# A change to a kernel

A Trainium2 kernel in raw Bass. Each change is traced through the code before it is run; then its result is given, and at the end why.

## The inputs

From the reference program:

~~~python
D_MODEL = 1024
BATCH = 1
SEQ = 256
DEPTH = 2
N_EVEN = (DEPTH + 1) // 2
N_ODD = DEPTH // 2
N_Q_HEADS = 8
N_KV_HEADS = 2
HEAD_DIM = 64
Q_GROUP = N_Q_HEADS // N_KV_HEADS
WINDOW = 128
ATTN_BLOCK = 128
ALIBI_MAX = 8.0
CONV_WIDTH_B = D_MODEL // 2
CONV_GROUPS_B = 8
CONV_K_B = 3
Q_DIM = N_Q_HEADS * HEAD_DIM
KV_DIM = N_KV_HEADS * HEAD_DIM
EVEN_IN = Q_DIM + 2 * KV_DIM + 3 * CONV_WIDTH_B
EVEN_MIX = Q_DIM + CONV_WIDTH_B
EVEN_SPLITS = (Q_DIM, Q_DIM + KV_DIM, Q_DIM + 2 * KV_DIM, Q_DIM + 2 * KV_DIM + CONV_WIDTH_B, Q_DIM + 2 * KV_DIM + 2 * CONV_WIDTH_B)
LRU_WIDTH = D_MODEL
LRU_HEADS = 8
LRU_HEAD_DIM = LRU_WIDTH // LRU_HEADS
CONV_K_C = 4
LRU_C = 8.0
D_FF = (D_MODEL * 7) // 2
N_EXPERTS = 8
TOP_K = 2
MOE_BLOCK = 128
NORM_EPS = 1e-6
NEG_INF = -1e30
ROPE_THETA = 10000.0
Q_BLOCK = 128
BIG = 1e9
NSA_HEADS = 8
NSA_KV_GROUPS = 2
NSA_HEADS_PER_GROUP = NSA_HEADS // NSA_KV_GROUPS
CMP_BLOCK = 32
CMP_STRIDE = 16
CMP_HIDDEN = 256
SLC_BLOCK = 64
SLC_TOPK = 16
def setup_inputs(seed=0):
    out = dict(first_inputs(seed))
    for name, value in second_inputs(seed + 1).items():
        if name != "x":
            out[name + "_2"] = value
    return out
def setup_inputs(seed=0):
    import zlib
    import numpy as np
    out = dict(_drawn_inputs(seed))
    spreads = {}
    factors = {'hy_q_gain': 6.118,
     'hy_k_gain': 2.854,
     'rg_gate_a_b': 50.456,
     'rg_gate_x_b': 28.748,
     'cmp_pos_k_2': 32.298,
     'cmp_pos_v_2': 3.238,
     'diff_lk1_2': 5.555,
     'diff_lk2_2': 8.0,
     'sgu_norm_2': 7.964,
     'b_merge_2': 8.0,
     'hy_sinks': 8.0,
     'diff_subln_2': 2.954}
    for name, (base, spread) in spreads.items():
        noise = np.random.default_rng([zlib.crc32(name.encode()), seed]).standard_normal(out[name].shape)
        drawn = base * np.exp(spread * noise) if base else spread * noise
        out[name] = __import__('jax').numpy.asarray(drawn.astype(out[name].dtype))
    for name, factor in factors.items():
        out[name] = (out[name] * factor).astype(out[name].dtype)
    return out
~~~

## The kernel

This version passes the check below. Parts that the changes do not touch are left out, as marked.

~~~python
import math
from contextlib import ExitStack
import numpy as np
import concourse.bass as bass
from concourse import mybir
F32 = mybir.dt.float32
I32 = mybir.dt.int32
U32 = mybir.dt.uint32
ACT = mybir.ActivationFunctionType
ALU = mybir.AluOpType
AX = mybir.AxisListType
P = 128
D = 1024
KT = D // P
T = 256
# ... lines 16 to 19 left out
SLOTS = 6
# ... lines 21 to 24 left out
CAP = 84
# ... lines 26 to 76 left out
def fused_two_blocks(nc, ins, out):
# ... lines 78 to 80 left out
    with ExitStack() as ctx:
# ... lines 82 to 84 left out
        def sem(name):
            if name not in sems:
                sems[name] = ctx.enter_context(nc.semaphore(name))
            return sems[name]
        X = sb("x_res", [P, TT_, D])
        hT = sb("h_feat", [P, KT, T])
        ring = sb("weight_ring", [P, SLOTS, SLOTW])
        PJ = sb("proj", [P, 7680])
        ST = sb("stage", [P, 5120])
        TT = sb("heads_feat", [P, 6144])
        SG = sb("merge_gates", [P, 6144])
        GT = sb("gelu_tmp", [P, 2048])
        SC = sb("scores", [P, 2, 4, T])
# ... lines 98 to 108 left out
        router_w = sb("router_w", [P, KT, NEXP])
        gates = sb("moe_gates", [P, TT_, NEXP])
        wga = sb("nsa_gate_w", [P, KT, 24])
        GA = sb("nsa_gates", [P, TT_, 24])
        posr = sb("cmp_pos_rows", [32, 2, P])
        posT = sb("cmp_pos_cols", [P, 2, 32])
        cmp_sum = sb("cmp_sum", [P, 64])
        w2k = sb("cmp_w2k", [P, 2, 2, HD])
        w2v = sb("cmp_w2v", [P, 2, HD])
        hid = sb("cmp_hidden", [P, 2, 2, 2 * NCMP])
        hidv = sb("cmp_hidden_rep", [P, 2, 2, 4, 32])
# ... lines 120 to 125 stand in the diff
            SG[:, i * SLOTW:(i + 1) * SLOTW] for i in range(3)] + [PJ[:, 1536 + i * SLOTW:1536 + (i + 1) * SLOTW] for i in range(3)]
        GM = TT[:, 0:NEXP * T]
        hcur = TT[:, 2048:2048 + KT * CAP].rearrange("p (k c) -> p k c", k=KT)
        gcur = TT[:, 3072:3072 + T]
        ycur = TT[:, 4096:4096 + D]
        yfeat = TT[:, 5120:5120 + KT * CAP].rearrange("p (d c) -> p d c", d=KT)
        rank = small[:, 360:376].rearrange("p (t e) -> p t e", t=TT_)
        picked = small[:, 376:392].rearrange("p (t e) -> p t e", t=TT_)
        count8 = small[:, 392:400]
        iotac = PJ[:, 1408:1408 + CAP]
        tri = TT[:, 3328:3328 + P]
# ... lines 137 to 142 left out
        HB = SC[:, 0, :, :].rearrange("p (a f) t -> p a f t", a=2)
# ... lines 144 to 146 left out
        TH = GT[:, 0:1024].rearrange("p (a n) -> p a n", a=2)
        THS = GT[:, 0:4 * CAP]
        AAS = GT[:, 1024:1024 + 4 * CAP]
        AA = GT[:, 1024:2048].rearrange("p (a n) -> p a n", a=2)
# ... lines 151 to 155 left out
        SGv = SG[:, :].rearrange("p (n t) -> p n t", t=T)
        PJ2 = PJ[:, :].rearrange("p (t c) -> p t c", t=TT_)
# ... lines 158 to 160 left out
        QKV = PJ[:, 0:1536].rearrange("p (t c) -> p t c", t=TT_)
        HYC = PJ[:, 1536:1536 + 3072].rearrange("p (n t) -> p n t", t=T)
        HYX = PJ[:, 4608:4608 + 4 * 258].rearrange("p (n t) -> p n t", t=258)
        BM = SG[:, 0:2048].rearrange("p (h s) -> p h s", h=8)
        RY = PJ[:, 0:2048].rearrange("p (n t) -> p n t", t=T)
        RX = PJ[:, 2048:2048 + 8 * 259].rearrange("p (n t) -> p n t", t=259)
        RC = PJ[:, 4608:4608 + 2048].rearrange("p (n t) -> p n t", t=T)
# ... lines 168 to 229 left out
        norm_powers = [i for i, n in enumerate(POWER_ORDER) if n == "norm"]
# ... lines 231 to 252 left out
        def w_slot(q):
            return ring[:, q % SLOTS, :]
# ... lines 255 to 264 left out
        def _(sp):
            def load(q, src, shape=None, ecount=None):
                if ecount is not None or q >= SLOTS:
                    sp.wait_ge(sem("slots_used"), q - SLOTS + 1 + (0 if ecount is None else ecount))
# ... lines 269 to 271 left out
                sp.dma_start(dst, src).then_inc(sem(f"slot_in{q % SLOTS}"), 16)
# ... lines 273 to 282 left out
            def experts(wg, wu, wd):
# ... lines 284 to 288 left out
                def step(e, s, x, held_step=False):
                    for j in range(2):
                        load(q0 + j, columns_of(wg, e, s, j), 4, x)
                    for j in range(2):
                        if not (held_step and 2 + j == HELD_SLOT):
                            load(q0 + 2 + j, columns_of(wu, e, s, j), 4, x)
                    for j in range(2):
                        load(q0 + 4 + j, rows_of(e, s, j), 2, x)
# ... lines 297 to 307 left out
            def ffn(name, wg, wu, wd, steps):
                q0 = SLOT[name]
                def expert(e):
                    ec = 0
                    def step(s, b, x):
                        load(b, up(wg, e, s), KT, x)
                        load(b + 1, up(wu, e, s), KT, x)
                        load(b + 2, down(wd, e, s - 1, steps), 2, x)
# ... lines 316 to 324 left out
            def overflow(wg, wu, wd, steps):
                def put(q, src, k, extra, wait):
                    if wait:
                        sp.wait_ge(sem("slots_used_over"), q - SLOTS + 1 + extra)
                    sp.dma_start(w_slot(q).rearrange("p (k n) -> p k n", k=k), src).then_inc(
                        sem(f"slot_in_over{q % SLOTS}"), 16)
                sp.wait_ge(sem("slots_used"), SLOT["in0"])
                with sp.Fori(0, NEXP) as e:
# ... lines 333 to 336 left out
                    def step(s, b, x):
                        put(b, up(wg, e, s), KT, x, b >= SLOTS)
                        put(b + 1, up(wu, e, s), KT, x, b + 1 >= SLOTS)
                        put(b + 2, down(wd, e, s - 1, steps), 2, x, b + 2 >= SLOTS)
# ... lines 341 to 355 left out
            sp.wait_ge(sem("slots_used"), SLOT["ffn0"] + 1)
# ... lines 357 to 390 left out
        def _(pool):
# ... lines 392 to 424 left out
            def held_to_ring():
                q = SLOT["moe"] + HELD_STEP * SLOTS + HELD_SLOT
                for e in range(NEXP):
                    pool.wait_ge(sem(f"held_in{e}"), 16)
                    pool.wait_ge(sem("slots_used"), q + e * MOE_SLOTS - SLOTS + 1)
                    pool.tensor_copy(w_slot(q), held[e]).then_inc(sem(f"slot_in{q % SLOTS}"), 16)
# ... lines 431 to 487 left out
        def _(pe):
            n_act, n_dve, n_slot = [0], [0], [0]
            def act_job(emit, slot_job=False):
# ... lines 491 to 493 left out
                emit(ps[:, n % 2, :]).then_inc(sem("slots_used" if slot_job else "act_full"), 1)
                n_act[0] += 1
            def dve_job(emit, slot_job=False):
                n = n_dve[0]
                if n >= 2:
                    pe.wait_ge(sem("dve_drained"), n - 1)
                emit(ps[:, 2 + n % 2, :]).then_inc(sem("slots_used" if slot_job else "dve_full"), 1)
                n_dve[0] += 1
            def slot():
                q = n_slot[0]
                pe.wait_ge(sem(f"slot_in{q % SLOTS}"), 16 * (q // SLOTS + 1))
                n_slot[0] += 1
                return w_slot(q)
# ... lines 507 to 514 left out
            def paired(out_, lhs, rhs, start, stop):
                for c in (0, 64):
                    mm = pe.matmul(out_[c:c + 64], lhs[:, c:c + 64], rhs, start=start, stop=stop)
                return mm
            def token_major(lhs, w, n=COLS, kt=KT):
                def emit(bank):
                    for t in range(TT_):
                        for k in range(kt):
                            mm = (paired if n < P else pe.matmul)(bank[:, t * n:(t + 1) * n], lhs(k, t), w[:, k, :],
# ... lines 524 to 534 left out
            def h_tok(k, t):
                return hT[:, k, t * P:(t + 1) * P]
            def h_all(k):
                return hT[:, k, :]
# ... lines 539 to 548 left out
            def h_of(i):
                def part(k, t, first):
                    if first and k % 4 == 0:
                        pe.wait_ge(sem("dve_drained"), JOB[f"norm{i}"] + 2 * t + k // 4 + 1)
# ... lines 553 to 565 left out
            def start_stage(i, half):
                h, n = h_of(i), n_act[0]
                banks = [ps[:, (n + j) % 2, :] for j in range(2)]
# ... lines 569 to 576 left out
                half(h, w[0], banks[0], 1, True).then_inc(sem("slots_used"), 1)
                half(h, w[1], banks[1], 1, False).then_inc(sem("slots_used"), 1)
                n_act[0] += 2
            def out_stage(lhs, by_feature=False):
                ws = []
                def out_cols(t, c):
                    return ps[:, 4 + 2 * t + c // 2, (c % 2) * COLS:(c % 2 + 1) * COLS]
                if by_feature:
                    ws = [slot().rearrange("p (k n) -> p k n", k=KT) for c in range(4)]
                    for k in range(KT):
                        for c in range(4):
                            mm = pe.matmul(out_cols(0, c), lhs(k, 0, c == 0), ws[c][:, k, :],
                                           start=(k == 0 and c % 2 == 0), stop=(k == KT - 1), skip_group_check=True)
                    mm.then_inc(sem("y_first_full"), 1)
                for t in range(1 if by_feature else 0, TT_):
                    for c in range(4):
                        if t == 0:
                            ws.append(slot().rearrange("p (k n) -> p k n", k=KT))
                        for k in range(KT):
                            mm = pe.matmul(out_cols(t, c), lhs(k, t, c == 0), ws[c][:, k, :],
                                           start=(k == 0), stop=(k == KT - 1))
                        if t == 1:
# ... lines 599 to 605 stand in the diff
            def gate_up(q, s, rounds, wait, rhs=hT, n=T, over=""):
                for b in range(2):
                    w = landed(q + b, rounds, over).rearrange("p (k n) -> p k n", k=KT)
                    if b == 0 and wait is not None:
                        pe.wait_ge(sem("hidden_ready" + over), wait)
                    bank = ps[:, 2 * (s % 2) + b, :]
                    for m in range(2):
                        for k in range(KT):
# ... lines 614 to 619 stand in the diff
                for f in range(2):
                    for t in range(TT_):
                        for h in range(2):
                            mm = pe.matmul(ps[:, 4 + 2 * t + h, :], HB[:, s % 2, f, t * P:(t + 1) * P],
                                           w[:, f, h * 512:(h + 1) * 512],
                                           start=(start and f == 0), stop=(stop and f == 1))
                mm.then_inc(sem("slots_used" + over), 1)
            def down_last(q, s):
                qs = (q, q + 1)
                w = []
                for t in range(TT_):
                    for j in range(2):
                        if t == 0:
                            w.append(landed(qs[j], 0).rearrange("p (f n) -> p f n", f=2))
                            pe.wait_ge(sem("hidden_ready"), steps_done[0] + s + j + 1)
                        for f in range(2):
                            for h in range(2):
                                mm = pe.matmul(ps[:, 4 + 2 * t + h, :], HB[:, (s + j) % 2, f, t * P:(t + 1) * P],
                                               w[j][:, f, h * 512:(h + 1) * 512], start=False, stop=(j == 1 and f == 1))
                        if t == 1:
                            mm.then_inc(sem("slots_used"), 1)
                        elif j == 1:
                            mm.then_inc(sem("y_first_full"), 1)
            def ffn(name, steps, after):
                q0 = SLOT[name]
                assert q0 == n_slot[0]
                a0, y0 = steps_done[0], experts_done[0]
                pe.wait_ge(sem("act_drained"), n_act[0])
                h = h_of(after)
                norm(after, 0)
                w = [landed(q0, 0).rearrange("p (k n) -> p k n", k=KT)]
                feature_half(h, w[0], ps[:, 0, :], 0, True)
                norm(after, 1)
                w.append(landed(q0 + 1, 0).rearrange("p (k n) -> p k n", k=KT))
                feature_half(h, w[1], ps[:, 1, :], 0, False)
                for b in range(2):
                    feature_half(h, w[b], ps[:, b, :], 1, b == 0).then_inc(sem("slots_used"), 1)
                gate_up(q0 + 2, 1, 0, a0 if a0 else None)
# ... lines 658 to 675 stand in the diff
                assert q0 == n_slot[0]
                pe.wait_ge(sem("act_drained"), n_act[0])
                pe.wait_ge(sem("dve_drained"), n_dve[0])
                def columns_by_tokens(b, banks, n, e):
                    for j in range(2):
                        w = landed(q0 + b + j, n).rearrange("p (k n) -> p k n", k=4)
                        if j == 0 and len(banks) == 1:
                            pe.wait_ge(sem("gate_sums_read"), n + 1)
                        elif len(banks) == 1:
                            pe.wait_ge(sem("tokens_ready"), e * 2 + 2)
# ... lines 686 to 688 left out
                        for m in range(4):
                            out_ = ps[:, banks[m // each], m % each * CAP:(m % each + 1) * CAP]
                            for k in range(4):
                                for c in (0, 64):
                                    mm = pe.matmul(out_[c:c + 64], w[:, k, m * P + c:m * P + c + 64],
                                                   hcur[:, 4 * j + k, :], start=(j == 0 and m % each == 0 and k == 0),
                                                   stop=(j == 1 and k == 3), skip_group_check=True)
                            if len(banks) == 2 and j == 1 and m == 1:
                                mm.then_inc(sem("up_half_full"), 1)
                        mm.then_inc(sem("slots_used"), 1)
                def down_wide(b, n):
                    for j in range(2):
                        w = landed(q0 + b + j, n).rearrange("p (f n) -> p f n", f=2)
                        pe.wait_ge(sem("expert_hidden"), n * 2 + 2 + j)
                        for f in range(2):
                            for d in range(KT):
                                for c in (0, 64):
                                    mm = pe.matmul(ps[c:c + 64, 4 + d // 4, (d % 4) * CAP:(d % 4 + 1) * CAP],
                                                   w[:, f, d * P + c:d * P + c + 64], HBS[:, 2 * j + f, :],
                                                   start=False, stop=(j == 1 and f == 1), skip_group_check=True)
                        mm.then_inc(sem("slots_used"), 1)
                def gather(e):
                    pe.wait_ge(sem("selection_ready"), e + 1)
                    for k in range(KT):
                        for t in range(TT_):
                            for c in (0, 64):
                                mm = pe.matmul(ps[c:c + 64, k // 4, k % 4 * CAP:(k % 4 + 1) * CAP],
                                               XN[:, t, k * P + c:k * P + c + 64], selcur[:, t, :],
                                               start=(k % 4 == 0 and t == 0), stop=(t == 1), skip_group_check=True)
                        if k % 4 == 3:
                            mm.then_inc(sem("gathered"), 1)
                def gate_matrices():
                    pe.wait_ge(sem("selection_gates_ready"), 1)
                    for e in range(NEXP):
                        b = (2, 3, 6, 7)[e // 2]
                        for t in range(TT_):
                            mm = pe.transpose(ps[0:CAP, b, (e % 2) * T + t * P:(e % 2) * T + (t + 1) * P], SELG[:, t, e, :],
# ... lines 726 to 728 left out
                def step(n, e):
                    columns_by_tokens(0, (0,), n, e)
                    columns_by_tokens(2, (1, 2), n, e)
                    down_wide(4, n)
                def turn(e):
                    pe.wait_ge(sem("expert_out_copied"), e + 1)
                    pe.wait_ge(sem("scatter_added"), e * 2 + 2)
                    for d in range(KT):
                        mm = pe.transpose(ps[0:CAP, 6 + d // 4, (d % 4) * P:(d % 4 + 1) * P], yfeat[:, d, :], ident[:, :])
                    mm.then_inc(sem("expert_out_turned"), 1)
                def scatter(t, e):
# ... lines 740 to 743 left out
                    for h in range(2):
                        mm = pe.matmul(ps[:, (6, 2)[t] + h, :], gcur[0:CAP, t * P:(t + 1) * P],
# ... lines 746 to 750 left out
                with pe.Fori(0, STEPS_M) as i:
                    step(i, 0)
                gate_matrices()
                with pe.Fori(0, NEXP - 1) as e:
# ... lines 755 to 761 left out
                    with pe.Fori(0, STEPS_M) as i:
                        step(e * STEPS_M + i + STEPS_M, e + 1)
# ... lines 764 to 769 left out
                experts_done[0] += 1
            def overflow(steps):
                o = "_over"
                with pe.Fori(0, NEXP) as e:
                    es, ea = e * (3 * steps // SLOTS), e * steps
                    pe.wait_ge(sem("ffn_out_over"), e + 1)
                    gate_up(0, 0, es, None, over=o)
                    gate_up(2, 1, es, None, over=o)
                    down(4, 0, es, ea + 1, True, False, o)
                    with pe.Fori(0, (steps - 2) // 2) as i:
                        for j in range(2):
                            s = 2 + j
                            x = ea + i * 2
                            gate_up(3 * s - 1, s, es + i, s - 1 + x, over=o)
                            down(3 * s + 1, s - 1, es + i, s + x, False, False, o)
                    down(3 * steps - 1, steps - 1, es, steps + ea, False, True, o)
            def ffn_drained():
                pe.wait_ge(sem("hidden_ready"), steps_done[0])
# ... lines 788 to 855 left out
            pe.wait_ge(sem("dve_drained"), JOB["hy_pv_end"])
# ... lines 857 to 889 left out
            pe.wait_ge(sem("dve_drained"), JOB["norm3"] + 2)
            router(0)
            norm(3, 1, 1)
            pe.wait_ge(sem("dve_drained"), JOB["norm3_end"])
# ... lines 894 to 896 left out
            def ranks(bank):
                pe.matmul(bank[:, 0:16], tri, picked.rearrange("p t e -> p (t e)"), start=True, stop=False,
                          skip_group_check=True)
# ... lines 900 to 910 left out
            for l in range(L2):
# ... lines 912 to 938 left out
                def emit(bank):
                    for k in range(8):
                        for j in range(4):
# ... lines 942 to 944 left out
                            if k == 7 and j < 3:
                                mm.then_inc(sem("slots_used"), 1)
# ... lines 947 to 1026 left out
                def meanwhile(i):
                    fill(FILL["units"][i + 1])
                    if i == TURN_AT:
                        pe.wait_ge(sem("nsa_ready"), 4 * (l + 1))
                        pe.wait_ge(sem("dve_drained"), sgu_done)
# ... lines 1032 to 1035 left out
                for n, i in enumerate(BRANCH_ORDER):
# ... lines 1037 to 1053 left out
        def _(act):
            n_job = [0]
            n_full = [0]
            def drain(move, q=None):
                n = n_job[0]
# ... lines 1059 to 1061 left out
                else:
                    act.wait_ge(sem("slots_used"), q + 1)
                move(ps[:, n % 2, :]).then_inc(sem("act_drained"), 1)
                n_job[0] += 1
            def copy(out_, in_):
                return act.activation(out_, in_, ACT.Copy)
            norms = [0]
            def sum_squares(t):
                act.activation(GT[:, 0:D], X[:, t, :], ACT.Square, accum_out=ssq[:, t:t + 1]).then_inc(
                    sem("sum_squares"), 1)
                act.wait_ge(sem("sum_squares"), 2 * norms[0] + t + 1)
            def norm(first_sem, first, second_sem, second):
                act.wait_ge(sem(first_sem), first)
                sum_squares(0)
                act.wait_ge(sem("rstd_ready"), norm_powers[2 * norms[0]] + 1)
                act.activation(XN[:, 0, :], X[:, 0, :], ACT.Copy, scale=rstd[:, 0:1]).then_inc(sem("xn_ready"), 1)
# ... lines 1078 to 1084 stand in the diff
                    act.wait_ge(sem("gate_ready" + over), ready)
                act.activation(TH[:, s % 2, :], ps[:, 2 * (s % 2), 0:n], ACT.Tanh, scale=0.5).then_inc(
                    sem("tanh_ready" + over), 1)
            def ffn(name, steps):
# ... lines 1089 to 1101 stand in the diff
                    act.memzero(ps[:, 4:6, 0:4 * CAP]).then_inc(sem("expert_sums_clear"), 1)
                def steps(e):
                    with act.Fori(0, STEPS_M) as i:
                        n = e * STEPS_M + i
                        act.wait_ge(sem("slots_used"), q0 + 2 + n * 6)
                        act.wait_ge(sem("gate_sums_read"), n + 1)
                        act.activation(THS, ps[:, 0, 0:4 * CAP], ACT.Tanh, scale=0.5).then_inc(sem("gate_tanh"), 1)
                def sums_out(e):
                    act.wait_ge(sem("slots_used"), q0 + MOE_SLOTS + e * MOE_SLOTS)
                    act.activation(yfeat, ps[:, 4:6, 0:4 * CAP].rearrange("p a (d c) -> p a d c", d=4),
                                   ACT.Copy).then_inc(sem("expert_out_copied"), 1)
                def rows_out(e):
                    act.wait_ge(sem("expert_out_turned"), e + 1)
                    act.activation(ycur[0:CAP, :], ps[0:CAP, 6:8, :].rearrange("p a b -> p (a b)"),
# ... lines 1116 to 1119 left out
                for j in range(2):
                    act.wait_ge(sem("gate_matrices_full"), j + 1)
                    act.activation(GM[0:CAP, 4 * j * T:4 * (j + 1) * T],
                                   ps[0:CAP, (2, 6)[j]:(4, 8)[j], :].rearrange("p a b -> p (a b)"), ACT.Copy).then_inc(
                        sem("gate_matrices_copied"), 1)
                with act.Fori(0, NEXP - 1) as e:
# ... lines 1126 to 1132 left out
            def overflow(steps):
                o = "_over"
                with act.Fori(0, NEXP) as e:
                    es, ea = e * (3 * steps), e * steps
                    act.wait_ge(sem("ffn_out_over"), e + 1)
                    step(0, 0 + es, None, over=o)
                    step(1, 2 + es, None, over=o)
                    with act.Fori(0, (steps - 2) // 2) as i:
                        for j in range(2):
                            s = 2 + j
                            step(s, 3 * s - 1 + es + i * 6, s - 1 + ea + i * 2, over=o)
            units = [0]
            def attention(kinds, sinks=False, between=None):
# ... lines 1146 to 1161 left out
                for i, (kd, t, g) in enumerate(todo):
                    u = u0 + i
                    for j in range(t + 1):
                        if u >= 2 and j == 0:
                            act.wait_ge(sem("dve_full"), pv_full[u - 2])
                        drain(lambda bank: copy(PT[:, u % 2, j * 512:(j + 1) * 512], bank))
# ... lines 1168 to 1174 left out
            drain(lambda bank: copy(COL[:, 0:na], bank[:, 0:na]))
            def hy_in(i):
                c = HY_ORDER[i]
                if i < 3:
                    drain(lambda bank: copy(QKV[:, :, c * COLS:(c + 1) * COLS],
                                            bank.rearrange("p (t n) -> p t n", t=2)), SLOT["hy_in"] + i)
                else:
                    drain(lambda bank: copy(HYC[:, 2 * (c - 3):2 * (c - 3) + 2, :],
# ... lines 1183 to 1185 left out
            drain(lambda bank: copy(COL[:, P:P + nb], bank[:, 0:nb]))
            act.wait_ge(sem("act_drained"), JOB["params_b_end"])
            act.activation(HCOL[:, 0:na], COL[:, 0:na], ACT.Copy, scale=0.5).then_inc(sem("half_cols"), 1)
            act.activation(HCOL[:, P:P + nb], COL[:, P:P + nb], ACT.Copy, scale=0.5).then_inc(sem("half_cols"), 1)
            act.wait_ge(sem("half_cols"), 2)
            for j in range(3):
                drain(lambda bank: copy(TTv[:, 2 * j:2 * j + 2, :], bank.rearrange("p (m n) -> p m n", m=2)))
            attention(1, True, lambda i: hy_in({-1: 7, 2: 8}[i]) if i in (-1, 2) else None)
            for j in range(2):
                drain(lambda bank: copy(TTv[:, 8 + 2 * j:10 + 2 * j, :], bank.rearrange("p (m n) -> p m n", m=2)))
# ... lines 1196 to 1200 left out
            def x_part(c):
                drain(lambda bank: copy(RX[:, 2 * c:2 * c + 2, 3:259], bank.rearrange("p (m n) -> p m n", m=2)),
                      SLOT["rg_x"] + c)
            def y_part(c):
                def move(bank):
                    copy(PJ[:, 512 * c:512 * c + 512], bank)
                    return act.activation(RG[:, 512 * c:512 * c + 512], bank, ACT.Square, scale=math.sqrt(0.044715))
                drain(move, SLOT["rg_y"] + c)
            def y_tanh(c):
                act.wait_ge(sem("rg_gelu_in"), c + 1)
                g = RG[:, 512 * c:512 * c + 512]
                act.activation(g, g, ACT.Tanh, scale=GELU_C).then_inc(sem("rg_gelu_tanh"), 1)
            TR = SG[:, 0:2048].rearrange("p (h t) -> p h t", h=8)
            TI = SG[:, 2048:4096].rearrange("p (h t) -> p h t", h=8)
            TA = SG[:, 4096:6144].rearrange("p (h t) -> p h t", h=8)
            def gate_part(h):
                def gates_of(bank):
                    act.activation(TR[:, h, :], bank[:, 0:T], ACT.Tanh, scale=0.5, bias=half("rg_gate_a_b", h))
# ... lines 1219 to 1222 left out
                act.wait_ge(sem("act_drained"), n_job[0])
# ... lines 1224 to 1249 left out
            for l in range(L2):
# ... lines 1251 to 1265 left out
                def inputs(c, q):
                    drain(lambda bank: copy(PJ2[:, :, c * COLS:(c + 1) * COLS],
# ... lines 1268 to 1273 left out
                def fill(count):
                    for _ in range(count):
                        c = filled[0] - N_Z
                        def move(bank):
                            for m in range(2):
                                x = act.activation(SGv[:, 2 * c + m, :], bank[:, m * T:(m + 1) * T], ACT.Tanh,
                                                   scale=0.5, bias=half("b_merge_2", 24 * l + 2 * c + m))
                            return x
                        if c < 0:
                            def z_part(bank, i=filled[0]):
                                z = bank.rearrange("p (t n) -> p t n", t=2)
                                copy(PJ2[:, :, 2816 + COLS * i:2816 + COLS * (i + 1)], z)
                                return act.activation(GZ[:, :, COLS * i:COLS * (i + 1)], z, ACT.Square,
                                                      scale=math.sqrt(0.044715))
# ... lines 1288 to 1291 left out
                drain(lambda bank: copy(posT[:, :, :], bank[:, 0:64].rearrange("p (i j) -> p i j", i=2)))
                for j in range(12):
                    drain(lambda bank: copy(TTv[:, 2 * j:2 * j + 2, :], bank.rearrange("p (m n) -> p m n", m=2)))
# ... lines 1295 to 1298 left out
                drain(lambda bank: copy(CR, bank[:, 0:COLS]), SLOT[f"cmp{l}"] + 3)
                def hidden(bank):
                    v = bank[:, 0:2 * 64].rearrange("p (m i g n) -> p m i g n", m=2, i=2, g=2)
                    for i in range(2):
                        x = copy(hid[:, i, :, :].rearrange("p m (g n) -> p m g n", g=2), v[:, :, i, :, 0:NCMP])
# ... lines 1304 to 1306 left out
                act.activation(GT[:, 256:376], GT[:, 256:376], ACT.Tanh, scale=GELU_C).then_inc(sem("cmp_gelu_tanh"), 1)
                fill(FILL["gelu"])
                drain(lambda bank: copy(SWT[:, :, :], bank.rearrange("p (g s) -> p g s", g=4)))
                drain(lambda bank: copy(kcT[:, :], bank[:, 0:30]))
                def diag(bank):
                    for g in range(2):
                        for h in range(4):
                            x = copy(VB[32 * h:32 * h + 32, g, h, :], bank[32 * h:32 * h + 32, g * HD:(g + 1) * HD])
# ... lines 1315 to 1319 left out
                act.activation(GZ, GZ, ACT.Tanh, scale=GELU_C).then_inc(sem("sgu_gelu_tanh"), 1)
                fill(FILL["softmax"])
                for i in range(4):
                    drain(lambda bank: copy(PT[:, 0, i * P:(i + 1) * P], bank[:, 0:P]))
# ... lines 1324 to 1328 left out
                def turned(j):
                    drain(lambda bank: copy(TTv[:, 2 * j:2 * j + 2, :], bank.rearrange("p (m n) -> p m n", m=2)))
# ... lines 1331 to 1340 left out
                if l == L2 - 1:
                    act.dma_start(SG[:, 0:D], ins["final_norm_2"].partition_broadcast(P)).then_inc(sem("final_gain_in"), 16)
# ... lines 1343 to 1348 left out
        def _(dve):
            n_job = [0]
            links = [0]
            def link(ins_):
                links[0] += 1
                ins_.then_inc(sem("dve_linked"), 1)
                dve.wait_ge(sem("dve_linked"), links[0])
            n_full = [0]
            def drain(move, q=None, extra=None):
                n = n_job[0]
                if q is None:
                    n_full[0] += 1
                    dve.wait_ge(sem("dve_full"), n_full[0])
                else:
                    dve.wait_ge(sem("slots_used"), q + 1)
                if extra is not None:
                    extra(ps[:, 2 + n % 2, :])
                move(ps[:, 2 + n % 2, :]).then_inc(sem("dve_drained"), 1)
                n_job[0] += 1
            norms, powers = [0], [0]
            def tt(o, a, b, op):
                return dve.tensor_tensor(o, a, b, op)
            def stt(o, a, s, b, op0, op1):
                return dve.scalar_tensor_tensor(out=o, in0=a, scalar=s, in1=b, op0=op0, op1=op1)
            def power(out_, sums, n, name, eps=EPS):
                dve.tensor_scalar(out_, sums, 1.0 / n, eps, ALU.mult, ALU.add).then_inc(sem("ms_ready"), 1)
# ... lines 1375 to 1381 left out
            def norm(gain, second=None, between=None):
                def turned(t):
                    for j in range(2):
                        g = COL[:, gain + 4 * j:gain + 4 * j + 4].unsqueeze(2).to_broadcast([P, 4, P])
                        drain(lambda bank: tt(hT[:, 4 * j:4 * j + 4, t * P:(t + 1) * P],
# ... lines 1387 to 1400 left out
            firsts, outs = [0], [0]
            def y_half(t, scale):
                return stt(X[:, t, :], ps[:, 4 + 2 * t:6 + 2 * t, :].rearrange("p a b -> p (a b)"), scale, X[:, t, :],
                           ALU.mult, ALU.add)
            def first_half(scale):
                firsts[0] += 1
                dve.wait_ge(sem("y_first_full"), firsts[0])
                y_half(0, scale).then_inc(sem("x_first_ready"), 1)
            def out_stage(scale, name, gain, between=None):
                first_half(scale)
                def second():
# ... lines 1412 to 1418 stand in the diff
                stt(AA[:, p, :], TH[:, p, :], 1.0, ps[:, 2 * p, 0:n], ALU.add, ALU.mult).then_inc(
                    sem("gate_ready" + over), 1)
                dve.wait_ge(sem("gate_ready" + over), done + 1)
                dve.wait_ge(sem("slots_used" + over), q + 2)
                h = HB[:, p, :, :].rearrange("p f t -> p (f t)")
                tt(h, AA[:, p, :], ps[:, 2 * p + 1, 0:n], ALU.mult).then_inc(sem("hidden_ready" + over), 1)
            def flush(gate, name, done):
                for t in range(TT_):
                    r = y_half(t, gate(t))
                r.then_inc(sem(name), 1)
# ... lines 1429 to 1443 stand in the diff
                    dve.wait_ge(sem("slots_used"), q0 + 3 * steps)
                    y_half(1, 0.5).then_inc(sem("ffn_out"), 1)
                return second
            def moe(meanwhile):
                q0 = SLOT["moe"]
                for name in ("scatter_added", "gate_sums_read", "expert_hidden"):
                    dve.engine_nop().then_inc(sem(name), 1)
                hidden = HBS.rearrange("p f c -> p (f c)")
                def added(t, e):
                    dve.wait_ge(sem("scatter_full"), e * 2 + t + 1)
                    y = ps[:, (6, 2)[t]:(8, 4)[t], :].rearrange("p a b -> p (a b)")
# ... lines 1455 to 1460 left out
                def tokens(e):
                    g0 = at["norm_ffn"] + 8
                    for b in range(2):
                        dve.wait_ge(sem("gathered"), e * 2 + b + 1)
                        tt(hcur[:, 4 * b:4 * b + 4, :], ps[:, b, 0:4 * CAP].rearrange("p (k c) -> p k c", k=4),
                               COL[:, g0 + 4 * b:g0 + 4 * b + 4].unsqueeze(2).to_broadcast([P, 4, CAP]),
                           ALU.mult).then_inc(sem("tokens_ready"), 1)
                def steps(e):
                    with dve.Fori(0, STEPS_M) as i:
# ... lines 1470 to 1472 left out
                        stt(AAS, THS, 1.0, ps[:, 0, 0:4 * CAP], ALU.add, ALU.mult).then_inc(sem("gate_sums_read"), 1)
                        dve.wait_ge(sem("gate_sums_read"), n + 2)
                        dve.wait_ge(sem("up_half_full"), n + 1)
                        tt(hidden[:, 0:2 * CAP], AAS[:, 0:2 * CAP], ps[:, 1, 0:2 * CAP], ALU.mult).then_inc(
                            sem("expert_hidden"), 1)
                        dve.wait_ge(sem("slots_used"), q0 + 4 + n * 6)
                        tt(hidden[:, 2 * CAP:4 * CAP], AAS[:, 2 * CAP:4 * CAP], ps[:, 2, 0:2 * CAP],
# ... lines 1480 to 1495 left out
                with dve.Fori(0, NEXP - 1) as e:
# ... lines 1497 to 1502 left out
                outs_done[0] += 1
                added(1, NEXP).then_inc(sem("ffn_out"), 1)
                dve.wait_ge(sem("ffn_out"), outs_done[0])
                dve.wait_ge(sem("scatter_added"), 2 * NEXP + 2)
            def overflow(steps):
# ... lines 1508 to 1512 left out
                with dve.Fori(0, NEXP) as e:
                    es, ea = e * (3 * steps), e * steps
                    step(0, 0 + es, 0 + ea, over=o)
                    step(1, 2 + es, 1 + ea, over=o)
                    with dve.Fori(0, (steps - 2) // 2) as i:
                        for j in range(2):
                            s = 2 + j
                            step(s, 3 * s - 1 + es + i * 6, s + ea + i * 2, over=o)
# ... lines 1521 to 1523 left out
            def attention(kinds, mask_of, finish, sinks=False):
                u0 = units[0]
                todo = [(kd, t, g) for kd in range(kinds) for t in range(TT_) for g in range(2)]
                def masked(i):
# ... lines 1528 to 1535 left out
                    stt(s, ps[:, 4 + 2 * b:6 + 2 * b, :].rearrange("p a (c n) -> p (a c) n", c=2)[:, :, 0:nk],
# ... lines 1537 to 1539 left out
                    if sinks:
# ... lines 1541 to 1543 left out
                        link(tt(sks[:, b, :].rearrange("p (r c) -> p r c", r=2), sk, mv, ALU.subtract))
# ... lines 1545 to 1547 left out
                for i, (kd, t, g) in enumerate(todo):
# ... lines 1549 to 1660 left out
            def gelu_of(i):
                y, g = PJ[:, i * 512:(i + 1) * 512], RG[:, i * 512:(i + 1) * 512]
                dve.wait_ge(sem("act_drained"), JOB["rg_mix"] + RG_ORDER.index(f"y{i}") + 1)
                stt(g, g, 1.0, y, ALU.add, ALU.mult).then_inc(sem("rg_gelu_in"), 1)
# ... lines 1665 to 1704 left out
            def top_two(t):
                drain(lambda bank: dve.tensor_copy(lg[:, t, :], bank[:, 0:NEXP]))
                dve.wait_ge(sem("dve_drained"), n_job[0])
# ... lines 1708 to 1717 left out
            tt(e2, top8[:, :, 1], top8[:, :, 0], ALU.subtract).then_inc(sem("moe_gate_arg"), 1)
            def gate_weights():
# ... lines 1720 to 1729 left out
                dve.wait_ge(sem("dve_drained"), n_job[0])
                dve.tensor_scalar(over_i[:, :], over_f, float(CAP), None, ALU.is_gt).then_inc(sem("overflow_known"), 1)
            drain(lambda bank: dve.tensor_copy(small[:, 360:376], bank[:, 0:16]))
            dve.wait_ge(sem("dve_drained"), n_job[0])
# ... lines 1734 to 1746 left out
            for l in range(L2):
# ... lines 1748 to 1826 left out
                dve.wait_ge(sem("dve_drained"), n_job[0])
                link(dve.tensor_reduce(cmx, pc, AX.X, ALU.max))
                tt(pc, pc, cmx.unsqueeze(3).to_broadcast([P, 2, 8, NCMP]), ALU.subtract).then_inc(sem("cmp_shifted"), 1)
                z = PJ2[:, :, 2816:3840]
                dve.wait_ge(sem("act_drained"), JOB[f"fill_gelu{l}_end"])
                stt(GZ, GZ, 1.0, z, ALU.add, ALU.mult).then_inc(sem("sgu_gelu_in"), 1)
# ... lines 1833 to 1841 left out
                stt(z, GZ, 1.0, z, ALU.add, ALU.mult).then_inc(sem("sgu_z_ready"), 1)
# ... lines 1843 to 1846 left out
                dve.wait_ge(sem("dve_drained"), n_job[0])
# ... lines 1848 to 1851 left out
                for t in range(TT_):
                    stt(v[:, t, :], v[:, t, :], vrs[:, t, 0:1], sgn_row, ALU.mult, ALU.mult).then_inc(
# ... lines 1854 to 1861 left out
                def finish(kd, t, g, b):
                    if kd < 2:
# ... lines 1864 to 1868 left out
                        dve.wait_ge(sem("dve_drained"), n_job[0])
# ... lines 1870 to 1880 left out
                    dve.wait_ge(sem("dve_drained"), n_job[0])
# ... lines 1882 to 1894 left out
                for n, i in enumerate(BRANCH_ORDER):
# ... lines 1896 to 1899 left out
                    for c in range(4):
# ... lines 1901 to 1903 left out
                        drain(lambda bank: stt(tmp, g, 1.0, bank.rearrange("p (m t) -> p m t", m=2), ALU.add, ALU.mult),
                              SLOT[f"branch{l}"] + 2 * n + c // 2 if c % 2 else None)
                        dve.wait_ge(sem("dve_drained"), n_job[0])
# ... lines 1907 to 1912 left out
            for t in range(TT_):
# ... lines 1914 to 1917 left out
                stt(XN[:, t, :], X[:, t, :], rstd[:, t:t + 1], SG[:, 0:D], ALU.mult, ALU.mult).then_inc(sem("y_ready"), 1)
# ... lines 1919 to 1943 left out
~~~

## The check

Each version is built for the chip and then run in the instruction-level simulator with its race detector on. The run must end, and the outputs must be finite and agree with the reference within bounds. A version can fail by a data race, a semaphore race, a deadlock, NaN or inf, wrong values, a read of memory that it has not written, or a refusal by the build. The simulator fills memory that was never written with NaN and refuses most reads of bytes that still belong to an earlier tile. The race detector takes semaphore waits and drains, with what follows from them, as order. Queue order serves between TensorE's matmuls and transposes, except in the row-tile case below; on another engine it does not order a compute instruction's write after an earlier compute instruction's read, whatever the distance. It also counts as data races, when nothing orders them, two engines on one PSUM bank and 32-partition quadrant, reads included; two matmuls from different row tiles of one tiling mode into one bank and quadrant; and two Pool instructions in which different Q7 cores both read or both write the same 16 partitions, the cores being counted from each operand's start partition. A wait on an engine's compute instruction covers its earlier compute instructions. Most reads of SBUF or PSUM bytes last written under another tensor's name are refused, padding included.

## Change 1, to the kernel above

~~~diff
--- before.py
+++ after.py
@@ -120,6 +120,10 @@
         kcT = sb("cmp_keys", [P, 2 * NCMP])
         VB = sb("cmp_values_diag", [P, 2, 4, HD])
         ps = ctx.enter_context(nc.psum_tensor("ps", [P, 8, 512], F32))
+        WS = PJ[:, 0:4096].rearrange("p (b m k n) -> p b m k n", b=2, m=4, k=4)
+        HS = PJ[:, 4096:6144].rearrange("p (m k n) -> p m k n", m=4, k=4)
+        PR = (PJ[:, 6144:7680], SG[:, 0:1536])
+        GU = SG[:, 1536:2560].rearrange("p (b c) -> p b c", b=2)
         selcur = TT[:, 2720:2720 + TT_ * CAP].rearrange("p (t c) -> p t c", t=TT_)
         SELG = PJ[:, 0:TT_ * NEXP * CAP].rearrange("p (t e c) -> p t e c", t=TT_, e=NEXP)
         held = [PT[:, :, :].rearrange("p a n -> p (a n)"), ST[:, 2048:4096]] + [
@@ -599,7 +603,7 @@
                             mm.then_inc(sem("slots_used"), 1)
                         elif c == 3:
                             mm.then_inc(sem("y_first_full"), 1)
-            steps_done, experts_done = [0], [0]
+            steps_done, experts_done, seven_done, calls = [0], [0], [0], [0]
             def landed(q, rounds, over=""):
                 pe.wait_ge(sem(f"slot_in{over}{q % SLOTS}"), rounds * 16 + 16 * (q // SLOTS + 1))
                 return w_slot(q)
@@ -614,6 +618,27 @@
                             mm = pe.matmul(bank[:, m * n:(m + 1) * n], w[:, k, m * P:(m + 1) * P], rhs[:, k, :],
                                            start=(k == 0), stop=(k == KT - 1))
                     mm.then_inc(sem("slots_used" + over), 1)
+            def seven(q, s, rounds, z, ready):
+                for b, name in ((0, "gate_copied"), (1, "up_copied")):
+                    w = landed(q + b, rounds).rearrange("p (j k i n) -> p j k i n", j=2, k=4, i=2)
+                    if b == 1:
+                        pe.wait_ge(sem("hidden_ready"), ready)
+                    pe.wait_ge(sem(name), z * 2 + 2)
+                    for n, (lhs, rhs) in enumerate((
+                            (w[:, 0, :, 0, :], hT[:, 0:4, 0:P]), (w[:, 1, :, 0, :], hT[:, 4:8, 0:P]),
+                            (w[:, 1, :, 1, :], HS[:, 3, :, :]), (WS[:, b, 0, :, :], HS[:, 0, :, :]),
+                            (WS[:, b, 1, :, :], HS[:, 1, :, :]), (WS[:, b, 3, :, :], hT[:, 4:8, P:2 * P]),
+                            (WS[:, b, 2, :, :], HS[:, 2, :, :]))):
+                        if n == 3:
+                            pe.wait_ge(sem("weights_summed"), z * 2 + b + 1)
+                        out_ = ps[:, 2 * b + n // 4, n % 4 * P:(n % 4 + 1) * P]
+                        for k in range(4):
+                            for c in (0, 64):
+                                mm = pe.matmul(out_[c:c + 64], lhs[:, k, c:c + 64], rhs[:, k, :],
+                                               start=(n % 4 == 0 and k == 0), stop=(k == 3), skip_group_check=True)
+                        if n == 3:
+                            mm.then_inc(sem("products_half_full"), 1)
+                    mm.then_inc(sem("slots_used"), 1)
             def down(q, s, rounds, ready, start, stop, over=""):
                 w = landed(q, rounds, over).rearrange("p (f n) -> p f n", f=2)
                 pe.wait_ge(sem("hidden_ready" + over), ready)
@@ -658,18 +683,23 @@
                 if y0:
                     pe.wait_ge(sem("ffn_out"), y0)
                 down(q0 + 4, 0, 0, a0 + 1, True, False)
+                z0 = seven_done[0] - 2
+                pe.wait_ge(sem("hidden_ready"), a0 + 1)
+                calls[0] += 1
+                pe.wait_ge(sem("tokens_summed"), calls[0])
                 with pe.Fori(0, (steps - 3) // 2) as i:
                     for j in range(2):
                         s = 2 + j
-                        gate_up(q0 + 3 * s - 1, s, i, a0 + s - 1 + i * 2)
+                        seven(q0 + 3 * s - 1, s, i, z0 + s + i * 2, a0 + s + i * 2)
                         down(q0 + 3 * s + 1, s - 1, i, a0 + s + i * 2, False, False)
                 for s in range(2 + (steps - 3) // 2 * 2, steps):
-                    gate_up(q0 + 3 * s - 1, s, 0, a0 + s - 1)
+                    seven(q0 + 3 * s - 1, s, 0, z0 + s, a0 + s)
                     if s < steps - 1:
                         down(q0 + 3 * s + 1, s - 1, 0, a0 + s, False, False)
                 down_last(q0 + 3 * steps - 2, steps - 2)
                 n_slot[0] += 3 * steps
                 steps_done[0] += steps
+                seven_done[0] += steps - 2
                 experts_done[0] += 1
             def moe():
                 q0 = SLOT["moe"]
@@ -1078,7 +1108,21 @@
                 act.wait_ge(sem(second_sem), second)
                 sum_squares(1)
                 norms[0] += 1
-            steps_done = [0]
+            steps_done, seven_done = [0], [0]
+            def products(b, q, z):
+                name = ("gate_copied", "up_copied")[b]
+                if b == 1:
+                    act.wait_ge(sem("up_combined"), z + 1)
+                act.wait_ge(sem("products_half_full"), z * 2 + b + 1)
+                copy(PR[b][:, 0:512], ps[:, 2 * b, :]).then_inc(sem(name), 1)
+                act.wait_ge(sem("slots_used"), q + 1 + b)
+                copy(PR[b][:, 512:896], ps[:, 2 * b + 1, 0:384]).then_inc(sem(name), 1)
+            def seven(s, q, z, ready):
+                products(0, q, z)
+                act.wait_ge(sem("gate_combined"), z + 1)
+                act.wait_ge(sem("gate_ready"), ready)
+                act.activation(TH[:, s % 2, :], GU[:, 0, :], ACT.Tanh, scale=0.5).then_inc(sem("tanh_ready"), 1)
+                products(1, q, z)
             def step(s, q, ready, n=512, over=""):
                 act.wait_ge(sem("slots_used" + over), q + 1)
                 if ready is not None:
@@ -1089,13 +1133,15 @@
                 q0, a0 = SLOT[name], steps_done[0]
                 step(0, q0, a0 - 1 if a0 else None)
                 step(1, q0 + 2, a0 if a0 else None)
-                with act.Fori(0, (steps - 2) // 2) as i:
+                z0 = seven_done[0] - 2
+                with act.Fori(0, (steps - 3) // 2) as i:
                     for j in range(2):
                         s = 2 + j
-                        step(s, q0 + 3 * s - 1 + i * 6, a0 + s - 1 + i * 2)
-                for s in range(2 + (steps - 2) // 2 * 2, steps):
-                    step(s, q0 + 3 * s - 1, a0 + s - 1)
+                        seven(s, q0 + 3 * s - 1 + i * 6, z0 + s + i * 2, a0 + s - 1 + i * 2)
+                for s in range(2 + (steps - 3) // 2 * 2, steps):
+                    seven(s, q0 + 3 * s - 1, z0 + s, a0 + s - 1)
                 steps_done[0] += steps
+                seven_done[0] += steps - 2
             def moe():
                 q0 = SLOT["moe"]
                 def clear_sums():
@@ -1412,7 +1458,51 @@
                     dve.wait_ge(sem("slots_used"), SLOT[name] + 4)
                     y_half(1, scale).then_inc(sem("out_added"), 1)
                 norm(gain, second, between)
-            steps_done, outs_done = [0], [0]
+            steps_done, outs_done, seven_done = [0], [0], [0]
+            def token_sums():
+                h = hT[:, :, :].rearrange("p (j k) (l n) -> p j k l n", j=2, l=2)
+                link(tt(HS[:, 0, :, :], h[:, 0, :, 1, :], h[:, 0, :, 0, :], ALU.subtract))
+                link(tt(HS[:, 1, :, :], h[:, 1, :, 1, :], HS[:, 0, :, :], ALU.subtract))
+                tt(HS[:, 2, :, :], h[:, 1, :, 1, :], h[:, 0, :, 1, :], ALU.subtract)
+                tt(HS[:, 3, :, :], h[:, 1, :, 0, :], HS[:, 1, :, :], ALU.subtract).then_inc(sem("tokens_summed"), 1)
+            def weight_sums(b, q, rounds, z):
+                n = z * 4 + 2 * b
+                dve.wait_ge(sem(f"slot_in{q % SLOTS}"), rounds * 16 + 16 * (q // SLOTS + 1))
+                w = w_slot(q).rearrange("p (j k i n) -> p j k i n", j=2, k=4, i=2)
+                tt(WS[:, b, 0, :, :], w[:, 0, :, 1, :], w[:, 1, :, 1, :], ALU.add).then_inc(sem("weights_linked"), 1)
+                tt(WS[:, b, 2, :, :], w[:, 0, :, 0, :], w[:, 0, :, 1, :], ALU.subtract)
+                dve.wait_ge(sem("weights_linked"), n + 1)
+                tt(WS[:, b, 1, :, :], WS[:, b, 0, :, :], w[:, 0, :, 0, :], ALU.subtract).then_inc(sem("weights_linked"), 1)
+                dve.wait_ge(sem("weights_linked"), n + 2)
+                tt(WS[:, b, 3, :, :], w[:, 1, :, 0, :], WS[:, b, 1, :, :], ALU.subtract).then_inc(sem("weights_summed"), 1)
+            def combined(b, z):
+                n = z * 4 + 2 * b
+                dve.wait_ge(sem(("gate_copied", "up_copied")[b]), z * 2 + 4)
+                pr = PR[b].rearrange("p (a n) -> p a n", n=P)
+                by_three = PR[b].rearrange("p (a n) -> p a n", n=3 * P)[:, :, 0:P]
+                o = GU[:, b, :].rearrange("p (i l n) -> p i l n", i=2, l=2)
+                tt(pr[:, 7, :], pr[:, 0, :], pr[:, 4, :], ALU.add).then_inc(sem("products_linked"), 1)
+                dve.wait_ge(sem("products_linked"), n + 1)
+                tt(pr[:, 8:10, :], pr[:, 7:8, :].to_broadcast([P, 2, P]), by_three[:, 1:3, :], ALU.add).then_inc(
+                    sem("products_linked"), 1)
+                dve.wait_ge(sem("products_linked"), n + 2)
+                tt(o[:, :, 0, :], by_three[:, 0:4:3, :], pr[:, 1:3, :], ALU.add)
+                tt(o[:, :, 1, :], pr[:, 8:9, :].to_broadcast([P, 2, P]), pr[:, 5:7, :], ALU.add).then_inc(
+                    sem(("gate_combined", "up_combined")[b]), 1)
+            def seven(s, q, rounds, z, done, more):
+                p = s % 2
+                combined(0, z)
+                if more:
+                    weight_sums(0, q + 3, rounds, z + 1)
+                dve.wait_ge(sem("tanh_ready"), done + 1)
+                stt(AA[:, p, :], TH[:, p, :], 1.0, GU[:, 0, :], ALU.add, ALU.mult).then_inc(sem("gate_ready"), 1)
+                combined(1, z)
+                dve.wait_ge(sem("gate_ready"), done + 1)
+                dve.wait_ge(sem("up_combined"), z + 2)
+                tt(HB[:, p, :, :].rearrange("p f t -> p (f t)"), AA[:, p, :], GU[:, 1, :], ALU.mult).then_inc(
+                    sem("hidden_ready"), 1)
+                if more:
+                    weight_sums(1, q + 4, rounds, z + 1)
             def step(s, q, done, n=512, over=""):
                 p = s % 2
                 dve.wait_ge(sem("tanh_ready" + over), done + 1)
@@ -1429,15 +1519,24 @@
                 dve.wait_ge(sem(name), done)
             def ffn(name, steps):
                 q0, a0 = SLOT[name], steps_done[0]
+                if not a0:
+                    dve.engine_nop().then_inc(sem("gate_copied"), 2)
+                    dve.engine_nop().then_inc(sem("up_copied"), 2)
+                    dve.engine_nop().then_inc(sem("up_combined"), 1)
+                z0 = seven_done[0] - 2
+                token_sums()
+                weight_sums(0, q0 + 5, 0, z0 + 2)
                 step(0, q0, a0)
+                weight_sums(1, q0 + 6, 0, z0 + 2)
                 step(1, q0 + 2, a0 + 1)
-                with dve.Fori(0, (steps - 2) // 2) as i:
+                with dve.Fori(0, (steps - 3) // 2) as i:
                     for j in range(2):
                         s = 2 + j
-                        step(s, q0 + 3 * s - 1 + i * 6, a0 + s + i * 2)
-                for s in range(2 + (steps - 2) // 2 * 2, steps):
-                    step(s, q0 + 3 * s - 1, a0 + s)
+                        seven(s, q0 + 3 * s - 1, i, z0 + s + i * 2, a0 + s + i * 2, True)
+                for s in range(2 + (steps - 3) // 2 * 2, steps):
+                    seven(s, q0 + 3 * s - 1, 0, z0 + s, a0 + s, s < steps - 1)
                 steps_done[0] += steps
+                seven_done[0] += steps - 2
                 outs_done[0] += 1
                 first_half(0.5)
                 def second():
~~~

### Trace

1. Diff inventory, in order.
- Views: WS = PJ 0:4096, HS = PJ 4096:6144, PR = PJ 6144:7680 and SG 0:1536, GU = SG 1536:2560.
- PE: `seven` uses banks 0,1 (gate) and 2,3 (up); it waits on gate_copied, up_copied, weights_summed, hidden_ready and increments products_half_full, slots_used. `ffn` waits tokens_summed.
- ACT: `products` and `seven`; the loop count becomes (steps-3)//2.
- DVE: `token_sums`, `weight_sums`, `combined`, `seven`; three priming `engine_nop`s; nine new semaphore names.

2. Arithmetic. Let A_ij = w[j,i] and B_jl = h[j,l].
- WS0 = A21+A22, WS1 = WS0-A11, WS2 = A11-A21, WS3 = A12-WS1.
- HS0 = B12-B11, HS1 = B22-HS0, HS2 = B22-B12, HS3 = B21-HS1.
- Products 0 to 6: A11B11, A12B21, A22·HS3, WS0·HS0, WS1·HS1, WS3·B22, WS2·HS2.
- pr7 = m0+m4. `by_three[1:3]` is pr3, pr6, so pr8 = pr7+m3 and pr9 = pr7+m6.
- Outputs: m0+m1, pr9+m2, pr8+m5, pr8+m6. These are the four blocks of the Winograd form. GU order (i,l,n) equals the old m*T+t order. The values are right.

3. Sizes. WS is 2·4·4·128 = 4096, HS is 2048, PR is 12·128 = 1536 = 4·384, and GU is 1024. All are views of existing tensors, so no space is added.

4. PSUM flags. `start=(n % 4 == 0 and k == 0)` is issued for c=0 and c=64, so both quadrant pairs of the bank are cleared once. Products 1 to 3 then find clear bits and overwrite first. The Trainium skill's PSUM page allows this for disjoint columns. Column halves share one row tile, so no row-tile clash arises.

5. PSUM reuse. At s=2 the gate writes bank 0 after `hidden_ready` a0+1, which covers the step 0 reads of banks 0 and 1. The up part waits hidden_ready a0+2, which covers step 1 on banks 2 and 3. ACT copies bank 0 while PE writes bank 1, after products_half_full. The next gate waits for both copies (2z+2). Closed.

6. Counts. D_FF 3584 gives 14 steps if a step covers 256 columns: Fori of 5 trips (s=2..11), tail 12 and 13.
- z=0: PE needs gate_copied 2, which the nop gives; DVE needs 4, the nop plus ACT's two.
- z=5: PE 12, DVE 14. z=11: PE 24, DVE 26. A second call starts at z=12 with 26 present and needs 26.
- up_combined: ACT needs z+1, DVE z+2, primed by 1.
- weights_linked and products_linked advance 4 per z, matching n = 4z+2b.
- products_half_full z*2+b+1 matches the PE order.
- Slots at s=13: q0+38, q0+39; `down_last` takes q0+40, q0+41.

7. Can DVE's slot waits lock? `weight_sums(0, q0+5)` needs a load gated on slots_used q0, reached by the earlier stage. q0+6 needs q0+1, which PE gives without DVE step 0. Inside the loop q+4 needs slots_used q-1, already passed. No cycle.

8. Reuse in SBUF. WS[0] is rewritten after gate_copied 2z+4, behind ACT's wait on slots_used for that gate. GU[1] is rewritten after up_copied, which follows PE's hidden_ready wait over the last read. PR[0] is rewritten by ACT after gate_combined; PR[1] after up_combined. AA and HB are covered by the same chain. The ring slot is released by PE after weights_summed, so DVE's reads are over.

9. Does `then_inc(..., 2)` on a nop build? The Trainium skill's overview says compute semaphores increment by 1; no printed builder check decides it. It stays a small risk.

10. Does `token_sums` read a settled hT? hT is written by DVE in `drain(lambda bank: tt(hT[...` and first read by DVE in `link(tt(HS[:, 0, ...` . Elsewhere DVE waits `dve_drained` at n_job before such reads. The new ffn path has only nops ahead of it, and none of its lines waits. The Trainium skill's VectorE page says the pipeline drain does not make a same-engine read-after-write safe. The tail of `norm` (1387 to 1400) is left out, so a wait there cannot be excluded. DVE had no printed need for one there until this change.

11. Who else owns SG 0:1536 during an ffn? ACT has `if l == L2 - 1: act.dma_start(SG[:, 0:D], ins["final_norm_2"]...)`, and DVE reads `SG[:, 0:D]` as the gain in the final `stt`. The guard sits inside the layer loop, which only makes sense if more of that layer follows it. The code `a0 - 1 if a0 else None` shows that ffn is called more than once. The exact call is in left-out lines. If it follows the DMA, `copy(PR[1][:, 0:512], ...)` writes SG 0:512 with no wait on final_gain_in: DMA and ACT write the same bytes unordered, and the final gain is lost. No diff hunk moves this load or adds a wait.

12. The held slots use SG and PJ for moe only. No printed line places their loads inside an ffn, and the exact DMA waits are left out.

13. Weighing. Arithmetic, counters, PSUM and the ring hold. Two places lack a printed order: DVE's read of hT straight after its own drains (met first, on every schedule if `norm` ends without a wait), and the final gain's DMA into SG under PR[1]. Both would surface as an unordered access before values are compared. The forecast is a data race, with a pass possible if the left-out lines order both.

Verdict before the run: it fails with a data race (chance of passing: 35 in 100).

### Result

The version failed with a data race.

~~~text
RaceCondition: Single-core race (core 0)
READ(h_feat) without proper synchronization with prior op WRITE(h_feat) which is DVE instruction #72, but this READ is only synchronized with DVE instructions through #71.
Prior Instruction I-8520 : DVE TensorTensor wait:S[dve_full]>=11 out=[dt.float32@h_feat_set+128:[[2048, 128], [256, 4], [1, 128]]] in=[dt.float32@ps_set+1024:[[4096, 128], [1, 512]], dt.float32@param_cols_set+16:[[256, 128], [1, 4], [0, 128]]] op=AluOpType.mult  update:S[dve_drained]++1
Current Instruction I-8526 : DVE TensorTensor out=[dt.float32@proj_set+4096:[[7680, 128], [1, 512]]] in=[dt.float32@h_feat_set+128:[[2048, 128], [256, 4], [1, 128]], dt.float32@h_feat_set:[[2048, 128], [256, 4], [1, 128]]] op=AluOpType.subtract  update:S[dve_linked]++1
~~~

## Trying a fix

Step 10 found it: I-8526 is the first `tt` of `token_sums`, reading `h_feat` at +128, which the `norm` drain I-8520 (DVE #72) wrote, while DVE is synchronized only through #71. A wait for all `n_job[0]` drains must precede the four reads.

~~~diff
--- before.py
+++ after.py
@@ -1461,4 +1461,5 @@
             steps_done, outs_done, seven_done = [0], [0], [0]
             def token_sums():
+                dve.wait_ge(sem("dve_drained"), n_job[0])
                 h = hT[:, :, :].rearrange("p (j k) (l n) -> p j k l n", j=2, l=2)
                 link(tt(HS[:, 0, :, :], h[:, 0, :, 1, :], h[:, 0, :, 0, :], ALU.subtract))
~~~

Every drain increments `dve_drained` once and `n_job[0]` counts those already issued, so the wait covers both halves of `hT` and needs no work still to come: it cannot lock. It runs in each `ffn` call and also orders the writes of `HS` and `WS` after DVE's earlier reads of `PJ`. The open risk is step 11: `PR[1]` may share `SG` with the final gain's load, depending on left-out lines. Chance of passing: 60 in 100.

The patched version failed with a data race.

~~~text
RaceCondition: Single-core race (core 0)
WRITE(merge_gates) without proper synchronization with prior op WRITE(merge_gates) that updates final_gain_in to 16, but this WRITE only waited on final_gain_in >= 0. The prior op is SDMA packets on HWDGE queue of Activation (qActDynamicHW) engines 0,1,2,3,4,5,6,7,8,9,10,11,12,13,14,15 (#24 on engine 0).
Prior Instruction I-8272 : ACT DMACopy wait:S[sum_squares]>=16 out=[dt.float32@merge_gates_set:[[6144, 128], [1, 1024]]] in=[dt.float32@in_final_norm_2_set:[[0, 128], [1, 1024]]] queue=qActDynamicHW mode=Copy oob_is_err=True cce_op=AluOpType.bypass single_packet=False ant_dge_precooked=True  update:S[final_gain_in]+=16
[cut]
~~~

### A second try, on top of the first

The run shows the first fault gone; a second, the suspect of step 11, now shows. I-8272 is `act.dma_start(SG[:, 0:D], ...)`: it fills `merge_gates` columns 0 to 1023 with the final gain after `sum_squares` 16. The later write waited on `final_gain_in` only to 0. The message is cut before naming it; likely it is the last `ffn` call's copy into `PR[1]`, SG 0:1536. Change 1's `PR` and `GU` lines set this off, giving that call SG 0:2560. A wait before the write would order it but destroy the gain, which the final `stt` still needs. The load and that read therefore need columns outside 0:2560; 2560:3584 fits in 6144. Moving `PR` and `GU` instead would claim new columns in every call.

~~~diff
--- before.py
+++ after.py
@@ -1386,5 +1386,5 @@
                 norm("x_first_ready", 4 + 2 * l, "out_added", 3 + l)
                 if l == L2 - 1:
-                    act.dma_start(SG[:, 0:D], ins["final_norm_2"].partition_broadcast(P)).then_inc(sem("final_gain_in"), 16)
+                    act.dma_start(SG[:, 2560:2560 + D], ins["final_norm_2"].partition_broadcast(P)).then_inc(sem("final_gain_in"), 16)
                 ffn(f"ffn{1 + l}", STEPS_2)
             act.wait_ge(sem("x_first_ready"), 3 + 2 * L2)
@@ -2016,5 +2016,5 @@
                 mean_square(t)
                 dve.wait_ge(sem("rstd_ready"), powers[0])
-                stt(XN[:, t, :], X[:, t, :], rstd[:, t:t + 1], SG[:, 0:D], ALU.mult, ALU.mult).then_inc(sem("y_ready"), 1)
+                stt(XN[:, t, :], X[:, t, :], rstd[:, t:t + 1], SG[:, 2560:2560 + D], ALU.mult, ALU.mult).then_inc(sem("y_ready"), 1)
 _OUT = (1, T, D)
 _NAMES = [
~~~

The gain then lies beside `GU`, which ends at column 2560, so neither `PR[1]` nor `GU` meets it, and load and read name the same columns. The merge gates that held 2560:3584 are read by the branch drains before the last `sum_squares`, as those in 0:1024 were. The risk is a left-out line that uses these columns late, or a wrong value that both races hid. Chance of passing: 80 in 100.

The patched version passed the check.

The pass confirms that the wait and the moved gain together satisfy the check; the patched version was not run on a chip. Both cure: `token_sums` now waits for the drains it reads, and the gain keeps columns that neither `PR[1]` nor `GU` takes. No part of the change is lost, though DVE now waits. Two points were inferred: that the colliding write was `PR[1]`'s, since the message is cut before it names the write, and when 2560:3584 falls free, which rests on left-out lines.

## Why change 1 failed

For the first fault the rule is that DVE's queue does not order its read after its own earlier write; the message applies it, and the Trainium skill's VectorE page agrees that the pipeline drain does not make such a read safe. Before the change the printed readers of `hT` were PE matmuls, and `h_of` made PE wait on `dve_drained`.

Harm on a chip is unclear there. The `j=1` drain stands between write and read, and that page measured one intervening DVE op as removing the stale read it tested, which is a measurement and no guarantee.

For the second fault the rule is that scratch may not share bytes with a load that is already issued and still to be read: a wait could order the two writes, but the later would destroy the earlier. Before the change the printed `ffn` steps kept their SBUF intermediates in `GT` and `SC`, so they left the gain's columns untouched.

The trace in hindsight. Steps 10 and 11 decided it, and both hold. Step 10 rested on the left-out tail of `norm`; the first result settles that no sufficient wait stands there. Step 11 rested on left-out call order; the run of the first patch settles that the gain's load meets a later unordered write into `SG`, and the patched version removes the overlap.

Step 13 was right to keep both suspects and to expect a data race. The recounts hold: 14 steps, 5 trips covering s=2..11, `gate_copied` 26 needed by DVE at z=11, slots q0+38 to q0+41.

Step 9's doubt is settled: the patched version keeps the same increments of 2 and passes.

To carry over. When a change adds a DVE read of bytes that DVE itself wrote earlier, look for a DVE wait or an explicit drain before the read that covers that write, here a wait on `dve_drained`; a wait that PE holds for the same tile serves only if DVE then waits, directly or through another engine, on PE work that follows it. When it also borrows columns as scratch, look for a load or any other write into them that is issued before and read after.
